# A change to a kernel

A Trainium2 kernel in Tile. Each change is traced through the code before it is run; then its result is given, and at the end why.

## The inputs

From the reference program:

~~~python
D_MODEL = 1024
BATCH = 1
SEQ = 512
DEPTH = 1
N_META = 16
BLOCK_Q = 128
RMS_EPS = 1e-6
MLA_HEADS = 16
MLA_Q_RANK = 256
MLA_KV_RANK = 128
MLA_NOPE_DIM = 64
MLA_ROPE_DIM = 32
MLA_V_DIM = 64
MLA_WIDTH = MLA_HEADS * MLA_V_DIM
MLA_SCALE = 1.0 / math.sqrt(MLA_NOPE_DIM + MLA_ROPE_DIM)
ROPE_THETA = 10000.0
FOX_HEADS = 16
FOX_HEAD_DIM = 64
FOX_WIDTH = FOX_HEADS * FOX_HEAD_DIM
FOX_SCALE = 1.0 / math.sqrt(FOX_HEAD_DIM)
IN_SPLITS = (MLA_Q_RANK, MLA_KV_RANK, MLA_ROPE_DIM, MLA_WIDTH,
             FOX_WIDTH, FOX_WIDTH, FOX_WIDTH, FOX_HEADS, FOX_WIDTH,
             D_MODEL, D_MODEL)
IN_WIDTH = sum(IN_SPLITS)
kernel_name = 'hybrid_mla_fox_gated_merge'
_drawn_inputs = setup_inputs
def setup_inputs(seed: int = 0) -> dict:
    key = jax.random.key(seed)
    ks = jax.random.split(key, 13)
    f32 = jnp.float32
    def gain(k, n):
        return 1.0 + 0.1 * jax.random.normal(k, (DEPTH, n), f32)
    def dense(k, fan_in, fan_out):
        return jax.random.normal(k, (DEPTH, fan_in, fan_out), f32) * fan_in ** -0.5
    return {
        'x': jax.random.normal(ks[0], (BATCH, SEQ, D_MODEL), f32),
        'meta_tokens': jax.random.normal(ks[1], (N_META, D_MODEL), f32),
        'pre_norm_g': gain(ks[2], D_MODEL),
        'w_in': dense(ks[3], D_MODEL, IN_WIDTH),
        'fox_forget_b': jax.random.uniform(ks[4], (DEPTH, FOX_HEADS), f32, 1.0, 4.0),
        'mla_q_norm_g': gain(ks[5], MLA_Q_RANK),
        'mla_kv_norm_g': gain(ks[6], MLA_KV_RANK),
        'w_uq': dense(ks[7], MLA_Q_RANK, MLA_HEADS * (MLA_NOPE_DIM + MLA_ROPE_DIM)),
        'w_ukv': dense(ks[8], MLA_KV_RANK, MLA_HEADS * (MLA_NOPE_DIM + MLA_V_DIM)),
        'w_br_mla': dense(ks[9], MLA_WIDTH, D_MODEL),
        'w_br_fox': dense(ks[10], FOX_WIDTH, D_MODEL),
        'w_out': dense(ks[11], D_MODEL, D_MODEL),
        'post_norm_g': gain(ks[12], D_MODEL),
    }
def setup_inputs(seed=0):
    import zlib
    import numpy as np
    out = dict(_drawn_inputs(seed))
    spreads = {}
    factors = {}
    for name, (base, spread) in spreads.items():
        noise = np.random.default_rng([zlib.crc32(name.encode()), seed]).standard_normal(out[name].shape)
        drawn = base * np.exp(spread * noise) if base else spread * noise
        out[name] = __import__('jax').numpy.asarray(drawn.astype(out[name].dtype))
    for name, factor in factors.items():
        out[name] = (out[name] * factor).astype(out[name].dtype)
    return out
~~~

## The kernel

This version passes the check below. Parts that the changes do not touch are left out, as marked.

~~~python
import math
from contextlib import ExitStack, nullcontext
import numpy as np
import concourse.bass as bass
import concourse.tile as tile
from concourse import mybir
from concourse.masks import make_identity
from concourse._compat import with_exitstack
F32 = mybir.dt.float32
F32R = mybir.dt.float32r
F16 = mybir.dt.float16
BF16 = mybir.dt.bfloat16
I32 = mybir.dt.int32
# ... lines 14 to 16 left out
PSUM = bass.MemoryType.PSUM
DRAM = bass.MemoryType.DRAM
D = 1024
S = 512
META = 16
L = S + META
NH = 16
KD = D // 128
EPS = 1e-6
R_Q = 256
R_KV = 128
NOPE = 64
ROPE = 32
HD = 64
THETA = 10000.0
O_CQ, O_ZM, O_FQ, O_FK, O_FV, O_F, O_ZF, O_GA, O_GB = 0, 416, 1440, 2464, 3488, 4512, 4528, 5552, 6576
NSM = R_Q + R_KV + ROPE + NH
SC_MLA = 1.0 / math.sqrt(NOPE + ROPE)
SC_FOX = 4.0 / math.sqrt(HD)
# ... lines 36 to 38 left out
SF_STEP = 272
PN_STEP = 5
HALF = 272
# ... lines 42 to 44 left out
def f32(ap):
    return ap.bitcast(F32)
@with_exitstack
def block_kernel(ctx: ExitStack, tc: tile.TileContext, x, meta_tokens, pre_norm_g, w_in, fox_forget_b,
# ... lines 49 to 53 left out
    win = w_in[0].rearrange("(k p) f -> p k f", p=128)
    wout = w_out[0].rearrange("(k p) f -> p k f", p=128)
    wbr = [w_br_mla[0].rearrange("(k p) f -> p k f", p=128), w_br_fox[0].rearrange("(k p) f -> p k f", p=128)]
    wuq = w_uq[0].rearrange("(k p) f -> p k f", p=128)
    wukv = w_ukv[0]
    const = ctx.enter_context(tc.tile_pool(name="const", bufs=1))
    dram = ctx.enter_context(tc.tile_pool(name="dram", bufs=1, space=DRAM))
    ident = const.tile([128, 128], F32, tag="ident", name="ident")
    make_identity(nc, ident)
# ... lines 63 to 68 stand in the diff
    nc.gpsimd.memset(spread, 2.0 ** -14)
    su = const.tile([128, 16], F32, tag="su", name="su")
    padp = ctx.enter_context(tc.tile_pool(name="padp", bufs=1, side="right"))
    pad = padp.tile([128, 40], F32, tag="pad", name="pad")
    c_dram = dram.tile([NH, L], F32, tag="cdram", name="c_dram")
    qpe_dram = dram.tile([NH, 2, 2, 16, S], F32, tag="qpedram", name="qpe_dram")
    wp = ctx.enter_context(tc.tile_pool(name="wp", bufs=3))
    UP = 16
    uid = [0]
    written, sums_out = [False], []
    behind, lead, exps, held, first, halved, lowered = [], [], [], [], [], {}, {}
    def dma(out, src, start=None):
        with tc.issue_after(sums_out[0]) if written[0] and sums_out else nullcontext():
            ins = (start or nc.sync.dma_start)(out=out, in_=src)
# ... lines 83 to 85 left out
    def mm(*a, **k):
        nc.tensor.matmul(*a, **k)
    def tps(*a):
        nc.tensor.transpose(*a)
    def split_lo(eng, lo, src, hi):
        return eng.tensor_tensor(out=lo, in0=src, in1=f32(hi), op=ALU.subtract)
    loads, more = [0], [None]
    def mla_room():
        return more[0].tile([128, 640], F32, tag="wm", name=f"wraw{uid[0]}", bufs=1)
    def wload(srcs, room=None):
        uid[0] += 1
        u = uid[0]
# ... lines 98 to 104 stand in the diff
        else:
            raw = wp.tile([128, 1024], F32, tag="wraw", name=f"wraw{u}")
        n = 0
        parts = []
        for src in srcs:
            dims = src.shape[1:]
            w = int(np.prod(dims))
            names = "abcd"[: len(dims)]
            pat = f"p ({' '.join(names)}) -> p {' '.join(names)}"
            rv = raw[:, n : n + w].rearrange(pat, **{c: d for c, d in zip(names, dims)})
            dma(rv, src)
# ... lines 116 to 122 stand in the diff
        return [wp.tile([128, 1088], F32R, tag=tag, name=f"{a}{u}", bufs=n)[:, up : up + 1024] for a in ("w", "wl")]
    def half_rooms(u):
        w = wp.tile([128, 1088], F32R, tag="w", name=f"w{u}", bufs=4)
        return w[:, 0:512], w[:, 512:1024]
    def wsplit(ld, up=0):
        u, raw, parts, n = ld
        if n > 512:
            wh, wl = room_of(u, up)
        else:
            wh, wl = half_rooms(u)
        with tc.issue_after(behind[0]) if behind else nullcontext(), tc.high_priority(offset=first[0]) if first else nullcontext():
            nc.scalar.copy(wh[:, :n], raw[:, :n])
        with tc.issue_after(held[0]) if held else nullcontext():
            split_lo(low[0], wl[:, :n], raw[:, :n], wh[:, :n])
# ... lines 137 to 139 left out
    def weights(srcs, wrap, up=0):
        st = {}
        def load():
            if "l" not in st:
                st["l"] = wload(srcs())
        def get():
            load()
            return wrap(wsplit(st["l"], up))
        get.load = load
        return get
    scp = ctx.enter_context(tc.tile_pool(name="scp", bufs=6))
    scale_bank, on, junk = [None], [nc.vector], []
    def scales(ws):
        st = {}
        def peak(j):
            raw = ws[j].load()[1]
            if "sc" not in st:
                st["sc"] = scp.tile([128, 16], F32, tag="sc", name=f"sc{ws[0].src and uid[0]}")
            mp = st["sc"][:, 0:2].bitcast(BF16)[:, j : j + 1]
            if on[0] is nc.scalar:
                with nc.allow_low_precision("a bound that becomes a power of two"):
                    tc.keep_in_program_order(nc.scalar.activation(junk[0], raw, AF.Abs, accum_out=mp))
            else:
                tc.keep_in_program_order(nc.vector.tensor_reduce(out=mp, in_=raw, op=ALU.max, axis=AX.X, apply_absolute_value=True))
        def run_():
            if "done" in st:
                return
            st["done"] = True
            for w in ws:
                w.peak()
            sc, n = st["sc"], len(ws)
            ps = scale_bank[0](f"scale{uid[0]}")[:, 0:n]
            mm(ps, spread, sc[:, 0:2].bitcast(BF16)[:, 0:n], start=True, stop=True)
            t, inv, r = (sc[:, o : o + n] for o in (3, 7, 11))
            with tc.high_priority(offset=200):
                nc.vector.tensor_scalar(out=t.bitcast(I32), in0=ps.bitcast(I32), scalar1=0x7F800000, scalar2=0x00800000,
                                        op0=ALU.bitwise_and, op1=ALU.bitwise_or)
                nc.vector.reciprocal(inv, t)
                nc.gpsimd.tensor_scalar(out=r, in0=t, scalar1=su[:, 5:6], scalar2=1.0, op0=ALU.mult, op1=ALU.mult)
            for j, w in enumerate(ws):
                w.s, w.r = inv[:, j : j + 1], r[:, j : j + 1]
        for j, w in enumerate(ws):
            w.scale, w.at = run_, j
            w.lift = lambda j=j: peak(j)
    class Halved:
        def __init__(self, src, room=None):
            self.src, self.room, self.ld, self.seen, self.scale, self.made = src, room, None, False, None, None
        def load(self):
            if self.ld is None:
                self.ld = wload([self.src()], self.room)
            return self.ld
        def peak(self):
            if not self.seen:
                self.seen = True
                self.lift()
        def __call__(self):
# ... lines 196 to 201 left out
            room = wp.tile([128, 1088], F32R, tag="w", name=f"w{u}", bufs=4)
            hi, lo = (room.bitcast(F16)[:, o : o + 1024] for o in (0, 1024))
# ... lines 204 to 213 left out
    def by_k(part, nk):
        h, l = (t.rearrange("p (k f) -> p k f", k=nk) for t in part)
        return (lambda k: h[:, k, :]), (lambda k: l[:, k, :])
# ... lines 217 to 230 left out
    def unit(name, getw, act, nk, sls, done, banks=None):
        st = {}
        out = []
        def prep():
            if "w" not in st:
                st["w"] = getw()
            return True
        for i, sl in enumerate(sls):
            n = sl.stop - sl.start
            for k in range(nk):
                def fn(i=i, sl=sl, k=k, n=n):
                    if "b" not in st:
                        st["b"] = prep()
                        for load in getattr(out[0][1], "nxt", ()):
                            load()
                    if k == 0:
                        st["ps"] = (banks or acc)(f"{name}{i}")
                    ps = st["ps"][:, :n]
                    (wh, wl), (ah, al) = st["w"], act(k)
                    for q, (w, a) in enumerate(((wh, ah), (wh, al), (wl, ah))):
                        mm(ps, w(k), a[:, sl], start=(k == 0 and q == 0), stop=(k == nk - 1 and q == 2))
                    if k == nk - 1:
                        done(i, ps)
                out.append((3 * n / 2.4, fn))
        out[0][1].prep = prep
        if hasattr(getw, "load"):
            out[0][1].load = getw.load
        if isinstance(getw, Halved):
            out[0][1].halved = getw
        return out
    keybank = [None]
    REAL = [slice(META, L)]
    ALLT = [slice(0, HALF), slice(HALF, L)]
    def u_act(k):
        return hTh[:, k, :], hTl[:, k, :]
    def cq_act(k):
# ... lines 267 to 272 stand in the diff
        for _, fn in steps:
            fn()
    fctx = ExitStack()
    hlp = fctx.enter_context(tc.tile_pool(name="hlp", bufs=2))
    fx = fctx.enter_context(tc.tile_pool(name="fx", bufs=1))
    KP = [fx.tile([128, L], F32R, tag=n, name=n) for n in ("KPH", "KPL")]
    nc.vector.memset(f32(KP[1]), 0.0)
    hls = {}
    def hl_done(key, n, w, getw=None):
        def done(i, ps):
            if i == 0:
                hls[key] = hlp.tile([128, 2, n], F32R, tag=f"hl{key[0]}", name="hl" + "".join(map(str, key)))
            hl = hls[key]
            o = w * i
            w_ = min(w, n - o)
            with tc.high_priority(offset=30), tc.issue_after(normed[0]) if key == ("q", 0, 0) else nullcontext():
                hi, lo = hl[:, 0, o : o + w_], hl[:, 1, o : o + w_]
                halved[key, i] = (nc.scalar.activation(hi, ps, AF.Copy, scale=getw.r) if getw else nc.scalar.copy(hi, ps)).ins
            with tc.high_priority(offset=30):
                lowered[key, i] = (nc.vector.scalar_tensor_tensor(out=lo, in0=ps, scalar=getw.r, in1=f32(hi), op0=ALU.mult,
# ... lines 293 to 303 stand in the diff
        pa1 = ph.enter_context(tc.tile_pool(name="pa1", bufs=1))
        pal = lctx.enter_context(tc.tile_pool(name="pal", bufs=1, side="right"))
        ppt = ph.enter_context(tc.tile_pool(name="ppt", bufs=2, space=PSUM))
        pps = ph.enter_context(tc.tile_pool(name="pps", bufs=2, space=PSUM, side="right"))
        warm = pa1.tile([1, 16], F32, tag="warm", name="warm")
        nc.scalar.activation(warm[:, 0:1], eps_t[0:1, 0:1], AF.Sqrt)
        hts = {}
        halves = (slice(0, 512), slice(512, D))
        def load_h(t):
            pool, tag = (wp, "wraw") if t < 3 else (pa, "ht")
            hts[t] = pool.tile([128, D], F32, tag=tag, name=f"ht{t}")
# ... lines 315 to 317 left out
            elif t < 4:
                nc.sync.dma_start(hts[t], x2[128 * t : 128 * t + 128])
            else:
                nc.sync.dma_start(hts[t][0:META], meta_tokens)
        load_h(0)
        g8 = pa1.tile([KD, 128], F32, tag="g8", name="g8")
        nc.sync.dma_start(g8, pre_norm_g[0].rearrange("(k p) -> k p", p=128))
        gcol = pa1.tile([128, KD], F32, tag="gcol", name="gcol")
# ... lines 326 to 342 left out
        gq = pa1.tile([128, R_Q + R_KV], F32, tag="gq", name="gq")
        nc.sync.dma_start(gq[:, 0:R_Q], mla_q_norm_g[0:1].broadcast_to([128, R_Q]))
        nc.sync.dma_start(gq[:, R_Q:], mla_kv_norm_g[0:1].broadcast_to([128, R_KV]))
        rt = pa1.tile([128, 5, 4, 16], F32, tag="rt", name="rt")
# ... lines 347 to 352 left out
        def rstd(dst, ss, n, epsc, rows, pin=lambda ins: ins):
# ... lines 354 to 356 left out
        hns, sts, pts0, squared = {}, {}, {}, {}
        def squares(t, pin):
            rows = 128 if t < 4 else META
            ht = hts[t]
            hn = hns[t] = pa.tile([128, D], F32, tag="hn", name=f"hn{t}", bufs=3)
            st1 = sts[t] = pa.tile([128, 16], F32, tag="st1", name=f"st1_{t}")
            if t == 0:
                for i, sl in enumerate(halves):
                    pin(nc.scalar.activation(hn[:, sl], ht[:, sl], AF.Square, accum_out=st1[:, 2 + i : 3 + i]))
                pin(nc.vector.tensor_scalar(out=st1[:, 0:1], in0=st1[:, 2:3], scalar1=1.0 / D, scalar2=EPS, op0=ALU.mult,
                                            op1=ALU.add))
                pin(nc.scalar.activation(st1[:, 1:2], st1[:, 3:4], AF.Sqrt, bias=st1[:, 0:1], scale=1.0 / D))
                pin(nc.vector.reciprocal(st1[:, 1:2], st1[:, 1:2]))
            else:
                pin(nc.scalar.activation(hn[:rows], ht[:rows], AF.Square, accum_out=st1[:rows, 0:1]))
                rstd(st1[:rows, 1:2], st1[:rows, 0:1], D, 0, rows, pin)
        def scaled(t, pin):
            rows = 128 if t < 4 else META
            for sl in halves if t == 0 else [slice(0, D)]:
                pin(nc.vector.tensor_scalar(out=hns[t][:rows, sl], in0=hts[t][:rows, sl], scalar1=sts[t][:rows, 1:2],
                                            scalar2=None, op0=ALU.mult))
        def turn(t, which=range(2)):
            rows = 128 if t < 4 else META
            for half in which:
                pt = acc(f"pt{t}_{half}").rearrange("p (a b) -> p a b", a=4) if t in (1, 4) else \
                    ppt.tile([128, 4, 128], F32, tag="pt", name=f"pt{t}_{half}")
                pts0[t, half] = pt
                for kk in range(4):
                    k = 4 * half + kk
                    tps(pt[:, kk, :rows], hns[t][:rows, 128 * k : 128 * k + 128], ident[:rows, :rows])
        def turned(t, lo, ks, pin):
# ... lines 388 to 396 stand in the diff
        def turned_all(t):
            rows, d0 = (128, META + 128 * t) if t < 4 else (META, 0)
            for half in range(2):
                um = pa.tile([128, 4, 16], F32, tag="um", name=f"um{t}_{half}")
                ks, ts = slice(4 * half, 4 * half + 4), slice(d0, d0 + rows)
                nc.vector.tensor_tensor(out=um, in0=pts0[t, half][:, :, :rows], op=ALU.mult,
# ... lines 403 to 422 stand in the diff
            if t not in psms:
                psms[t] = acc("psm4") if t == 4 else pps.tile([128, 512], F32, tag="psm", name=f"psm{t}")
            rows = 128 if t < 4 else META
            ts = slice(d0, d0 + rows)
            for k in ks:
                for q, (u, w) in enumerate(((uTh, wsh), (uTl, wsh), (uTh, wsl))):
                    if q in which:
                        mm(psms[t][:rows, q0:NSM], u[:, k, ts], w[:, k, q0:], start=(k == 0 and q == 0),
                           stop=(k == KD - 1 and q == 2))
        def back(t):
            rows, d0, q0 = (128, META + 128 * t, 0) if t < 4 else (META, 0, R_Q)
            psm = psms[t]
            sm = pa.tile([128, NSM], F32, tag="sm", name=f"sm{t}")
            st2 = pa.tile([128, 16], F32, tag="st2", name=f"st2_{t}")
# ... lines 437 to 443 stand in the diff
                for cs in range(2):
                    nc.vector.tensor_tensor(out=tm[i][:rows, cs], in0=psm[:rows, k0 + 16 * i : k0 + 16 * i + 16],
                                            in1=rt[:rows, t, 2 * i + cs], op=ALU.mult)
# ... lines 447 to 453 stand in the diff
            return sm
        def latent(t, sm):
            rows, d0, q0 = (128, META + 128 * t, 0) if t < 4 else (META, 0, R_Q)
            k0 = R_Q + R_KV
            pc = pps.tile([128, 4, 128], F32, tag="pc", name=f"pc{t}", bufs=1)
            i0 = q0 // 128
            for i in range(i0, 3):
                tps(pc[:, i, :rows], sm[:rows, 128 * i : 128 * i + 128], ident[:rows, :rows])
            tps(pc[0 : ROPE + NH, 3, :rows], sm[:rows, k0:NSM], ident[:rows, :rows])
            ds = slice(d0, d0 + rows)
            with tc.high_priority(offset=60):
                nc.scalar.copy(cTh[:, i0:3, ds], pc[:, i0:3, :rows])
                nc.scalar.copy(KP[0][0:ROPE, ds], pc[0:ROPE, 3, :rows])
                nc.scalar.activation(fT[:, ds], pc[ROPE : ROPE + NH, 3, :rows], AF.Identity, bias=fb)
                split_lo(nc.vector, cTl[:, i0:3, ds], pc[:, i0:3, :rows], cTh[:, i0:3, ds])
                split_lo(nc.vector, KP[1][0:ROPE, ds], pc[0:ROPE, 3, :rows], KP[0][0:ROPE, ds])
        order = tc.manual_schedule(engines={mybir.EngineType.PE})
        ph.enter_context(order)
        pin = tc.keep_in_program_order
        free = lambda ins: ins
        spun = acc("spun")
        for _ in range(10):
# ... lines 476 to 491 stand in the diff
        squares(1, pin)
        scaled(1, pin)
        for c in range(3):
            pin(small_hi(c, nc.gpsimd.tensor_copy))
        turned(0, 0, range(KD), pin)
        small(0, (0,), range(2))
        turn(1)
        turned(0, 1, range(KD), pin)
        pin(small_lo(0, nc.gpsimd))
        turned(1, 0, range(KD), pin)
        turned(1, 1, range(KD), pin)
        pin(small_hi(3, nc.scalar.copy))
        small(0, (1,), range(2))
        small(0, (0, 1), range(2, 6))
        small(1, (0, 1), range(6))
        small(0, (0, 1), range(6, KD))
# ... lines 508 to 515 stand in the diff
        scaled(4, pin)
        squares(3, pin)
        scaled(3, pin)
        small(0, (2,))
        sms = {0: back(0)}
        turn(2)
        turn(4)
# ... lines 523 to 566 stand in the diff
        nc.scalar.activation(fa[:, 0], fa[:, 0], AF.Exp, scale=-1.0)
# ... lines 568 to 584 stand in the diff
        with tc.issue_after(halved[("k", 1, 0), 1]):
            nc.scalar.activation(pad[0:1, 0:1], eps_t[0:1, 0:1], AF.Exp)
        nc.sync.dma_start(c_dram, fa[:, 0])
    scale_bank[0] = acc
# ... lines 589 to 609 stand in the diff
        def bank(tag):
            return lambda name: stp.tile([128, 512], F32, tag=tag, name=name)
        def ov_bank(name):
            return ovp.tile([128, 512], F32, tag="ov", name=name)
        def two(tag):
            return lambda name: bank(tag + name[-1])(name)
        keybank[0] = lambda name: bank("b0")(name) if name[-1] == "0" else acc(name)
        cb = [[thp.tile([128, L], F32, tag="th", name=f"cb{n}{h}") for h in range(2)] for n in "pm"]
        QP = ac.tile([128, S], F32R, tag="QP", name="QP")
        maskt = ac.tile([128, L + 16], BF16, tag="maskt", name="maskt")
        junk.append(ac.tile([128, 1024], BF16, tag="junk", name="junk"))
        on[0] = nc.scalar
        nc.gpsimd.memset(maskt, 0.0)
        nc.gpsimd.affine_select(out=maskt[:, 400:L], in_=maskt[:, 400:L], pattern=[[-1, 128]], base=0,
                                channel_multiplier=1, compare_op=ALU.is_ge, fill=NEG)
        pn = [ac.tile([128, n, 2, 128], F16, tag=f"pn{g}", name=f"pn{g}") for g, n in enumerate((17, 9))]
        ptt = ac.tile([128, 18, 512], F16, tag="pt", name="pt")
# ... lines 627 to 632 left out
        gT = []
# ... lines 634 to 637 left out
        def q_mla(pr):
            ld = []
            def load():
                if not ld:
                    ld.append(wload([wuq[:, :, 192 * pr : 192 * pr + 192], wukv[:, 256 * pr : 256 * pr + 256]], mla_room))
            def get():
                load()
                u, raw, _, _ = ld[0]
# ... lines 646 to 662 left out
        def pe_unit(g):
            def room():
# ... lines 665 to 676 left out
            def half(xi, ws=None):
# ... lines 678 to 685 left out
            for xi in range(2):
                get = (lambda: half(1)) if xi else weights(srcs, lambda ws: half(0, ws))
                def done(i, ps, xi=xi):
# ... lines 689 to 692 left out
            def rest(x):
                tt, rr = room()[1], results(x)
                with nullcontext() if g else tc.issue_after(masks[0]):
                    nc.gpsimd.tensor_tensor(out=tt[:, x], in0=tt[:, x], in1=tt[:, 3 - x], op=(ALU.subtract, ALU.add)[x])
                hi, lo = rr[:, 0], rr[:, 1]
                nc.gpsimd.tensor_copy(hi.bitcast(F32R), tt[:, x])
                split_lo(nc.gpsimd, lo.bitcast(F32R), tt[:, x], hi)
# ... lines 700 to 709 left out
            return out, rest, store
        mw = {}
        def k_mla(pr):
            return unit(f"mk{pr}", lambda: by_k(mw[pr][2], 1), ckv_act, 1, ALLT, hl_done(("k", 0, pr), L, HALF), two("b"))
        vsc = {}
        def v_unit(br, pr):
            st = {}
            if br == 0:
# ... lines 718 to 724 stand in the diff
                    st["ps"] = ps
                sc = st["sc"]
                nc.vector.tensor_reduce(out=sc[:, i : i + 1], in_=ps, op=ALU.max, axis=AX.X, apply_absolute_value=True)
                if i == 0:
                    return
                nc.vector.tensor_scalar(out=sc[:, 2:3], in0=sc[:, 0:1], scalar1=sc[:, 1:2], scalar2=None, op0=ALU.max)
                nc.vector.tensor_single_scalar(out=sc[:, 2:3].bitcast(I32), in_=sc[:, 2:3].bitcast(I32),
                                               scalar=0x7F800000, op=ALU.bitwise_and)
# ... lines 733 to 739 stand in the diff
                    nc.gpsimd.tensor_scalar(out=sc[:, 4:5], in0=sc[:, 2:3], scalar1=1.0 / PSCALE, scalar2=None, op0=ALU.mult)
                lead = st["ps"][:, 0:META]
                nc.scalar.activation(vh[:, 0, 0:64].rearrange("p (r c) -> p r c", c=32)[:, :, 0:META],
                                     lead.unsqueeze(1).broadcast_to([128, 2, META]), AF.Copy, scale=sc[:, 3:4])
                parts = [(vh[:, 0, 64 : 64 + META], lead, vh[:, 0, 0:META])]
                for q, p in enumerate((st["ps"][:, META:], ps)):
                    p = p.rearrange("p (j c) -> p j c", c=128)
                    hi, lo = (vh[:, 4 * q + 1 : 4 * q + 5].rearrange("p (j l) c -> p j l c", l=2)[:, :, l] for l in range(2))
                    nc.scalar.activation(hi, p, AF.Copy, scale=sc[:, 3:4])
                    parts.append((lo, p, hi))
                for lo, p, hi in parts:
                    nc.vector.scalar_tensor_tensor(out=lo, in0=p, scalar=sc[:, 3:4], in1=hi, op0=ALU.mult, op1=ALU.subtract)
# ... lines 752 to 754 left out
            return unit(f"v{br}{pr}", get, act, nk, ALLT, done, two("c")), [(0, tr)]
        sils = {}
        def z_unit(br, pr):
            w = win_w((O_ZM, O_ZF)[br], pr)
            def done(i, pz):
                sil = aw.tile([128, S], F32, tag="sil", name=f"sil{br}{pr}")
# ... lines 761 to 768 left out
            room = ov_bank if br and not pr else None
            return unit(f"z{br}{pr}", w, u_act, KD, REAL, done, room)
        def attention(br, pr):
            scale = (SC_MLA, SC_FOX)[br]
# ... lines 773 to 775 left out
            def sets(h, b, c0, w):
                hs = slice(64 * h, 64 * h + 64)
                qs, ks = slice(128 * b, 128 * b + 128), slice(c0, c0 + w)
# ... lines 779 to 805 left out
            def scores():
# ... lines 807 to 810 left out
                for rooms, parts in (([acc, acc], ((1, 0, 272, 0), (3, 0, CUT, 272))),
# ... lines 812 to 814 left out
                    own = []
# ... lines 816 to 827 left out
            def exponentials(bs):
                with tc.high_priority(offset=60):
                    for b in bs:
                        for h in range(2):
                            sf = sf_of(h, b)
                            exps[b // 3] = nc.scalar.activation(sf, sf, AF.Exp, bias=sums["nb"][:, h, b : b + 1],
                                                                scale=-1.0, accum_out=sums["su"][:, h, b : b + 1]).ins
# ... lines 835 to 837 left out
            def norm(g):
                def fn():
                    b0, nb_ = GRP[g][0], len(GRP[g])
                    su, ri = (sums[t][:, :, b0 : b0 + nb_] for t in ("su", "ri"))
# ... lines 842 to 847 left out
                    src = sfs[g][:, :, 0 : SF_STEP * nb_].rearrange("p h (b c) -> p h b c", b=nb_)[:, :, :, 0:META]
# ... lines 849 to 851 left out
                    hi, lo, hi2 = (dst[:, :, :, 32 * i : 32 * i + META] for i in range(3))
# ... lines 853 to 855 left out
                    def parts(b, h):
                        sf = sf_of(h, b)[:, META:].rearrange("p (j c) -> p j c", c=128)
                        t0 = PN_STEP * (b % 3) + 1
                        hi, lo = (pn[g][:, t0 : t0 + 2 * b + 2, h].rearrange("p (j l) c -> p j l c", l=2)[:, :, i]
                                  for i in range(2))
                        return sf, hi, lo, sums["ri"][:, h, b : b + 1]
                    def high(b, h):
                        sf, hi, _, rib = parts(b, h)
                        normed[:] = [nc.scalar.activation(hi, sf, AF.Copy, scale=rib).ins]
                    def lower(b, h):
                        sf, hi, lo, rib = parts(b, h)
                        nc.vector.scalar_tensor_tensor(out=lo, in0=sf, scalar=rib, in1=hi, op0=ALU.mult, op1=ALU.subtract)
                    early = three_first and g == 0
# ... lines 869 to 908 left out
        def masked_bias():
            for h in range(2):
                plain, masked = cb[0][h], cb[1][h]
                with tc.issue_after(lead[0]) if lead else nullcontext():
                    nc.gpsimd.tensor_copy(masked[:, 0:META], plain[:, 0:META])
                    masks[:] = [nc.gpsimd.affine_select(out=masked[:, META:].rearrange("p (b c) -> p b c", c=128),
                                            in_=plain[:, META:].rearrange("p (b c) -> p b c", c=128),
                                            pattern=[[0, 4], [-1, 128]], base=0, channel_multiplier=1,
                                            compare_op=ALU.is_ge, fill=NEG).ins]
# ... lines 918 to 921 left out
        def feed(br, pr):
            q = (q_mla, q_fox)[br](pr)
            k = (k_mla, k_fox)[br](pr)
            v, vts[br, pr] = v_unit(br, pr)
            return q, k, v
        def ahead(steps):
            fns = [fn for _, fn in steps if hasattr(fn, "load")]
            for n, fn in enumerate(fns):
                fn.nxt = [f.load for f in fns[n + 1 : n + 4] if not hasattr(f, "halved")]
# ... lines 931 to 937 stand in the diff
        feeds = {n: feed(*stages[n]) for n in range(1, len(stages))}
        last_gates = [gate_unit() for _ in range(3)]
        tail = gate_unit()
        after = [gate_unit() for _ in range(2)]
        def halves_of(units):
            ws = [u[0][1].halved for u in units]
            scales(ws)
            return ws
        sets = [halves_of(((tail, *after) if n + 1 == len(stages) else zs[pr + 1]) if not br else feeds[n + 2] if n + 2 < len(stages) else last_gates)
                for n, (br, pr) in enumerate(stages)]
        first_z = halves_of(zs[0])
        def call(*fns):
            return [(0, fn) for fn in fns]
        def peaks(ws, engine):
            on[0] = engine
            for w in ws:
                w.peak()
        def after_keys(w, pr):
            behind[:] = [halved[("k", 0, pr), 1]]
            w()
            behind.clear()
        def loads_of(ws):
            return call(*[w.load for w in ws])
        fills, middles = [], []
        for si, (br, pr) in enumerate(stages):
            last = si + 1 == len(stages)
            ws = sets[si]
            if br == 1:
                za, zb = zs[pr]
                q, k, v = feeds[si + 1]
                fill = (vts[br, pr] if pr else begun) + za + q + zb[:3] + k + zb[3:5] + v + call(ws[0]) + zb[5:] + call(lambda ws=ws, p=stages[si + 1]: after_keys(ws[1], p[1]))
                middles.append([])
            else:
                q, k, v = last_gates if last else feeds[si + 1]
                if last:
                    fill = vts[br, pr] + q + k + v[:2] + call(ws[0].scale, ws[0]) + v[2:] + call(ws[1])
                else:
                    fill = vts[br, pr] + q + k[:KD] + v[:4] + call(ws[0].scale, ws[0]) + v[4:8] + call(lambda n=si + 1: peaks(sets[n][2:], nc.vector)) + v[8:] + call(ws[1]) + k[KD:]
                middles.append([sets[si - 1][2]])
            if br and si:
                fill += sum(map(loads_of, sets[si + 2 : si + 3]), [])
            if si == 5:
                pe, rest1, _ = pe_unit(1)
# ... lines 981 to 988 stand in the diff
        for r in (64, 32, 96):
            nc.sync.dma_start(f32(KP[0][r : r + ROPE]), f32(KP[0][0:ROPE]))
# ... lines 991 to 1002 stand in the diff
        run(opening[-4:])
        behind.clear()
        late = []
        for si, (br, pr) in enumerate(stages):
            last = si + 1 == len(stages)
            sc, n0, n1, va = attention(br, pr)
            fill = fills[si]
            sc()
# ... lines 1011 to 1017 stand in the diff
                low[0] = nc.vector
                for ahead_ in [fn.prep for _, fn in fill[5:] if hasattr(fn, "prep")][:2]:
                    first[:] = [60]
                    with tc.issue_after(whole[0]):
                        ahead_()
                    first.clear()
                low[0] = nc.gpsimd
                n1()
                for w in sets[0]:
                    w.peak()
                run(fill[5:9])
                for w in sets[1] + sets[2]:
                    w.load()
                run(fill[9:])
            else:
                if si == 1:
                    stores(2, 4)
                run(fill[:3])
                if si == 2:
                    stores(4, 8)
                run(fill[3:5])
# ... lines 1039 to 1081 left out
    more[0], cycle[0], on[0] = None, 0, nc.vector
    fctx.close()
    cctx.close()
    low[0] = nc.vector
    with ExitStack() as mg:
# ... lines 1087 to 1090 left out
        HK = KD // 2
# ... lines 1092 to 1110 left out
        def py(i, br):
            def get():
                return by_k(wunit([wbr[br][:, :, 128 * i : 128 * i + 128]])[0], KD)
            def done(_, ps):
# ... lines 1115 to 1122 left out
        def tsum(n, half):
            ks = slice(2 * half, 2 * half + 2)
# ... lines 1125 to 1136 left out
        lo_, up = slice(0, 256), slice(256, 512)
# ... lines 1138 to 1146 left out
        def pair_py(i, br):
# ... lines 1148 to 1154 left out
            room = []
            def take(src):
                if not room:
                    uid[0] += 1
                    hl = room_of(uid[0], UP)
# ... lines 1160 to 1225 left out
        scale_bank[0] = bank_s
# ... lines 1227 to 1230 left out
        for i in range(HK):
# ... lines 1232 to 1239 left out
            if i == 0:
                for n, (q, c) in enumerate(((0, 0), (0, 1), (1, 1), (1, 0))):
                    for half in range(2):
                        k0 = HK * q + 2 * half
# ... lines 1244 to 1249 left out
        for n, i in enumerate(PAIRED):
# ... lines 1251 to 1256 left out
            elif n >= 4:
                done = n // 2 if n < 7 else HK
# ... lines 1259 to 1286 left out
        pin = tc.keep_in_program_order
# ... lines 1288 to 1301 left out
        def squares_of(src, t, n, w=512):
# ... lines 1303 to 1306 left out
        def scaled_g(t, sl, src=None):
# ... lines 1308 to 1364 left out
    half = ROPE // 2
# ... lines 1366 to 1394 left out
~~~

## The check

Each version is built for the chip and then run in the instruction-level simulator with its race detector on. The run must end, and the outputs must be finite and agree with the reference within bounds. A version can fail by a data race, a semaphore race, a deadlock, NaN or inf, wrong values, a read of memory that it has not written, or a refusal by the build. The simulator fills memory that was never written with NaN and refuses most reads of bytes that still belong to an earlier tile. Tile gives a tile its slot at its first write; tiles of one tag take their slots in the order in which the code first writes them, while other ready work may be reordered; a deadlock over slots is found when the kernel is built.

## Change 1, to the kernel above

~~~diff
--- before.py
+++ after.py
@@ -63,6 +63,7 @@
     eps_t = const.tile([128, 32], F32, tag="eps", name="eps_t")
     nc.gpsimd.memset(eps_t[:, 0:1], EPS)
     nc.gpsimd.memset(eps_t[:, 1:2], 4.0 * EPS)
+    nc.gpsimd.memset(eps_t[:, 2:3], 0.5)
     uTh, uTl = [const.tile([128, KD, L], F32R, tag=f"token{n}", name=n) for n in ("uTh", "uTl")]
     hTh, hTl = (const.tile([128, KD, ROW16 + L - META], F16, tag=f"token{n}", name=n)[:, :, ROW16 - META :] for n in ("hTh", "hTl"))
     spread = const.tile([128, 128], BF16, tag="spread", name="spread")
@@ -98,7 +99,7 @@
         loads[0] += room is None
         if room is not None:
             raw = room()
-        elif more[0] is not None and loads[0] % 7 > 4:
+        elif cycle[0] and loads[0] % 7 > 4:
             raw = more[0].tile([128, 1024], F32, tag="wraw2", name=f"wraw{u}")
         elif cycle[0] and loads[0] % cycle[0] < 2:
             raw = f32(wp.tile([128, 1088], F32R, tag="wb", name=f"wraw{u}", bufs=2)[:, 0:1024])
@@ -116,7 +117,7 @@
             parts.append((n, w))
             n += w
         return u, raw, parts, n
-    low, rooms, cycle = [nc.gpsimd], [0], [5]
+    low, rooms, cycle = [nc.gpsimd], [0], [0]
     def room_of(u, up=0):
         rooms[0] += 1
         tag, n = ("wb", 2) if rooms[0] % 3 == 0 else ("w", 4)
@@ -267,6 +268,12 @@
         return cTh[:, k, :], cTl[:, k, :]
     def ckv_act(k):
         return cTh[:, 2, :], cTl[:, 2, :]
+    def plain_w(off, i, up=0):
+        get = weights(lambda: [win[:, :, off + 128 * i : off + 128 * i + 128]], lambda w: by_k(w[0], KD), up)
+        get.r = eps_t[:, 2:3]
+        return get
+    def both_act(k):
+        return uTh[:, k, :], uTl[:, k, :]
     def win_w(off, i, room=None):
         return Halved(lambda: win[:, :, off + 128 * i : off + 128 * i + 128], room)
     def run(steps):
@@ -293,11 +300,11 @@
                                                                   op1=ALU.subtract) if getw else split_lo(nc.vector, lo, ps, hi)).ins
         return done
     def q_fox(pr):
-        w = win_w(O_FQ, pr)
-        return unit(f"fq{pr}", w, u_act, KD, REAL, hl_done(("q", 1, pr), S, S, w))
+        w, act = (win_w(O_FQ, pr), u_act) if pr else (plain_w(O_FQ, 0), both_act)
+        return unit(f"fq{pr}", w, act, KD, REAL, hl_done(("q", 1, pr), S, S, w))
     def k_fox(pr):
-        w = win_w(O_FK, pr)
-        return unit(f"fk{pr}", w, u_act, KD, ALLT, hl_done(("k", 1, pr), L, HALF, w), keybank[0])
+        w, act = (win_w(O_FK, pr), u_act) if pr else (plain_w(O_FK, 0, UP), both_act)
+        return unit(f"fk{pr}", w, act, KD, ALLT, hl_done(("k", 1, pr), L, HALF, w), keybank[0])
     lctx = ExitStack()
     with ExitStack() as ph:
         pa = ph.enter_context(tc.tile_pool(name="pa", bufs=2))
@@ -388,9 +395,9 @@
             rows, d0 = (128, META + 128 * t) if t < 4 else (META, 0)
             for k in ks:
                 src = pts0[t, k // 4][:, k % 4, :rows]
-                hi, gk = (uTh if t < 2 else hTh)[:, k, d0 : d0 + rows], gcol[:, k : k + 1]
+                hi, gk = uTh[:, k, d0 : d0 + rows], gcol[:, k : k + 1]
                 if lo:
-                    pin(nc.vector.scalar_tensor_tensor(out=uTl[:, k, d0 : d0 + rows], in0=src, scalar=gk, in1=f32(hi) if t < 2 else hi,
+                    pin(nc.vector.scalar_tensor_tensor(out=uTl[:, k, d0 : d0 + rows], in0=src, scalar=gk, in1=f32(hi),
                                                        op0=ALU.mult, op1=ALU.subtract))
                 else:
                     pin(nc.scalar.activation(hi, src, AF.Copy, scale=gk))
@@ -403,20 +410,13 @@
                                         in1=gcol[:, ks].unsqueeze(2).broadcast_to([128, 4, rows]))
                 nc.scalar.copy(uTh[:, ks, ts], um)
                 split_lo(nc.vector, uTl[:, ks, ts], um, uTh[:, ks, ts])
-                nc.gpsimd.tensor_copy(hTh[:, ks, ts], um)
-                nc.gpsimd.tensor_tensor(out=hTl[:, ks, ts], in0=um, in1=hTh[:, ks, ts], op=ALU.subtract)
-        def widened(t, half, lo):
-            ks, ts = slice(4 * half, 4 * half + 4), slice(META + 128 * t, META + 128 * t + 128)
-            if lo:
-                nc.gpsimd.tensor_copy(hTl[:, ks, ts], f32(uTl[:, ks, ts]))
-            else:
-                nc.gpsimd.tensor_copy(uTh[:, ks, ts], hTh[:, ks, ts])
         def narrowed(t):
-            ts = slice(META + 128 * t, META + 128 * t + 128)
-            rest = pa.tile([128, D], F32, tag="hn", name=f"rest{t}", bufs=3).rearrange("p (k s) -> p k s", k=KD)
-            nc.gpsimd.tensor_copy(hTh[:, :, ts], f32(uTh[:, :, ts]))
-            nc.gpsimd.tensor_tensor(out=rest, in0=f32(uTh[:, :, ts]), in1=hTh[:, :, ts], op=ALU.subtract)
-            nc.gpsimd.tensor_tensor(out=hTl[:, :, ts], in0=rest, in1=f32(uTl[:, :, ts]), op=ALU.add)
+            n, d0 = (128, META + 128 * t) if t < 4 else (META, 0)
+            ts = slice(d0, d0 + n)
+            rest = pa.tile([128, D], F32, tag="hn", name=f"rest{t}", bufs=3)[:, 0 : KD * n].rearrange("p (k s) -> p k s", k=KD)
+            nc.scalar.activation(hTh[:, :, ts], f32(uTh[:, :, ts]), AF.Copy, scale=su[:, 2:3])
+            for out, u, op, x in ((rest, uTh, ALU.subtract, hTh[:, :, ts]), (hTl[:, :, ts], uTl, ALU.add, rest)):
+                nc.vector.scalar_tensor_tensor(out=out, in0=f32(u[:, :, ts]), scalar=su[:, 2:3], in1=x, op0=ALU.mult, op1=op)
         psms = {}
         def small(t, which, ks=range(KD)):
             d0, q0 = (META + 128 * t, 0) if t < 4 else (0, R_Q)
@@ -437,7 +437,7 @@
             k0 = R_Q + R_KV
             both = [(a, b, i) for a, b, i in ((0, R_Q, 0), (R_Q, k0, 1)) if a >= q0]
             for a, b, i in both:
-                squared[t] = nc.scalar.activation(sm[:rows, a:b], psm[:rows, a:b], AF.Square, scale=su[:rows, 3 + i : 4 + i],
+                squared[t] = nc.scalar.activation(sm[:rows, a:b], psm[:rows, a:b], AF.Square, scale=(b - a) ** -0.5,
                                                   accum_out=st2[:rows, i : i + 1]).ins
             tm = [pa.tile([128, 2, 16], F32, tag="tm", name=f"tm{t}"), psm[:, NSM : NSM + 32].rearrange("p (c f) -> p c f", c=2)]
             for i in range(2):
@@ -447,7 +447,7 @@
             nc.vector.tensor_tensor(out=sm[:rows, k0 : k0 + 32].rearrange("p (a b) -> p a b", a=2), in0=tm[0][:rows],
                                     in1=tm[1][:rows], op=ALU.add)
             rstd(st2[:rows, 2 + both[0][2] : 4], st2[:rows, both[0][2] : 2], 1, 0, rows)
-            nc.scalar.activation(sm[:rows, k0 + 32 :], psm[:rows, k0 + 32 : NSM], AF.Copy, scale=su[:rows, 1:2])
+            nc.scalar.copy(sm[:rows, k0 + 32 :], psm[:rows, k0 + 32 : NSM])
             for a, b, i in both:
                 nc.vector.scalar_tensor_tensor(out=sm[:rows, a:b], in0=psm[:rows, a:b], scalar=st2[:rows, 2 + i : 3 + i],
                                                in1=gq[:rows, a:b], op0=ALU.mult, op1=ALU.mult)
@@ -476,16 +476,15 @@
             mm(spun, KP[1][:, 0:128], KP[1][:, 0:512], start=True, stop=True)
         gps = ppt.tile([128, 4, 128], F32, tag="pt", name="gps")
         tps(gps[:, 0, 0:KD], g8, ident[0:KD, 0:KD])
+        mm(gps[:, 1, 0:1], spread[0:KD], su[0:KD, 8:9].bitcast(BF16)[:, 0:1], start=True, stop=True)
         squares(0, pin)
         scaled(0, pin)
-        mm(gps[:, 1, 0:1], spread[0:KD], su[0:KD, 8:9].bitcast(BF16)[:, 0:1], start=True, stop=True)
-        pin(nc.vector.tensor_single_scalar(out=su[:, 0:1].bitcast(I32), in_=gps[:, 1, 0:1].bitcast(I32), scalar=0x7F800000,
-                                           op=ALU.bitwise_and))
-        pin(nc.vector.tensor_scalar(out=su[:, 1:2], in0=su[:, 0:1], scalar1=2.0 ** -100, scalar2=32.0, op0=ALU.max, op1=ALU.mult))
-        pin(nc.vector.reciprocal(su[:, 2:3], su[:, 1:2]))
-        pin(nc.vector.tensor_scalar(out=gcol, in0=gps[:, 0, 0:KD], scalar1=su[:, 2:3], scalar2=None, op0=ALU.mult))
-        for c, f in ((3, R_Q ** -0.5), (4, R_KV ** -0.5), (5, 0.5)):
-            nc.gpsimd.tensor_scalar(out=su[:, c : c + 1], in0=su[:, 1:2], scalar1=f, scalar2=None, op0=ALU.mult)
+        pin(nc.vector.tensor_copy(gcol, gps[:, 0, 0:KD]))
+        nc.vector.tensor_single_scalar(out=su[:, 0:1].bitcast(I32), in_=gps[:, 1, 0:1].bitcast(I32), scalar=0x7F800000,
+                                       op=ALU.bitwise_and)
+        nc.vector.tensor_scalar(out=su[:, 1:2], in0=su[:, 0:1], scalar1=2.0 ** -100, scalar2=32.0, op0=ALU.max, op1=ALU.mult)
+        nc.vector.reciprocal(su[:, 2:3], su[:, 1:2])
+        nc.gpsimd.tensor_scalar(out=su[:, 5:6], in0=su[:, 1:2], scalar1=0.5, scalar2=None, op0=ALU.mult)
         turn(0)
         for _ in range(4):
             mm(spun, KP[1][:, 0:128], KP[1][:, 0:512], start=True, stop=True)
@@ -508,8 +507,6 @@
         small(1, (0, 1), range(6, KD))
         for c in (1, 2, 3):
             pin(small_lo(c, nc.vector))
-        nc.gpsimd.tensor_scalar(out=rt, in0=rt, scalar1=su[:, 1:2], scalar2=1.0, op0=ALU.mult, op1=ALU.mult)
-        nc.gpsimd.tensor_scalar(out=gq, in0=gq, scalar1=su[:, 1:2], scalar2=1.0, op0=ALU.mult, op1=ALU.mult)
         squares(2, pin)
         scaled(2, pin)
         squares(4, pin)
@@ -523,44 +520,29 @@
         small(1, (2,))
         turned_all(4)
         turned(2, 0, range(KD), free)
-        for half in range(2):
-            widened(2, half, 0)
         turned(2, 1, range(KD), free)
         sms[1] = back(1)
-        narrowed(0)
-        narrowed(1)
         three, first_half, second_half = (0, 1, 2), range(KD // 2), range(KD // 2, KD)
         small(4, three)
         sms[4] = back(4)
         latent(0, sms[0])
         turn(3, (0,))
         turned(3, 0, first_half, free)
-        widened(3, 0, 0)
         turned(3, 1, first_half, free)
         small(2, three, first_half)
         turn(3, (1,))
         turned(3, 0, second_half, free)
-        widened(3, 1, 0)
         turned(3, 1, second_half, free)
-        qk = q_fox(0) + k_fox(0)
-        fq_, fk_ = (fn.halved for _, fn in qk if hasattr(fn, "halved"))
-        scales([fq_, fk_])
         latent(1, sms[1])
         small(2, three, second_half)
-        scale_bank[0] = lambda name: ppt.tile([128, 4, 128], F32, tag="pt", name=name)[:, 0]
-        fq_.scale()
-        for t in (2, 3):
-            for half in range(2):
-                widened(t, half, 1)
-        behind[:] = [squared[1]]
-        qk[0][1].prep()
         sms[2] = back(2)
         small(3, three, first_half)
         latent(4, sms[4])
         small(3, three, second_half)
         sms[3] = back(3)
         latent(2, sms[2])
-        qk[8][1].prep()
+        qk = q_fox(0) + k_fox(0)
+        behind[:] = [squared[1]]
         run(qk[:7])
         latent(3, sms[3])
         nc.scalar.activation(fa[:, 0], fT, AF.Abs)
@@ -568,17 +550,9 @@
         nc.scalar.activation(fa[:, 0], fa[:, 0], AF.Ln, bias=1.0)
         nc.gpsimd.tensor_scalar(out=fa[:, 1], in0=fT, scalar1=-1.0 / SC_FOX, scalar2=0.0, op0=ALU.mult, op1=ALU.max)
         nc.vector.scalar_tensor_tensor(out=fa[:, 1], in0=fa[:, 0], scalar=1.0 / SC_FOX, in1=fa[:, 1], op0=ALU.mult, op1=ALU.add)
-        early = [win_w(O_FV, 0), win_w(O_GB, 0)]
-        scales(early)
-        for w in early:
-            w.load()
-        run(qk[7:13])
-        for w in early:
-            w.peak()
-        early[0].scale()
-        early[0]()
-        run(qk[13:])
-        early[1]()
+        for t in (4, 0, 1, 2, 3):
+            narrowed(t)
+        run(qk[7:])
         with tc.issue_after(lowered[("k", 1, 0), 1]):
             nc.vector.tensor_tensor_scan(out=fa[:, 0], data0=fa[:, 1], data1=fa[:, 2], initial=0.0, op0=ALU.add,
                                          op1=ALU.add)
@@ -589,21 +563,21 @@
     PAIRED = [i + 4 * j for i in range(4) for j in range(2)]
     gates = [(i, br) for br in (1, 0) for i in PAIRED]
     thx = [None]
-    def gate_unit(room=None, w=None):
+    def gate_unit(room=None, own=False):
         i, br = gates.pop(0)
-        w = w or win_w((O_GA, O_GB)[br], i, room)
+        off = (O_GA, O_GB)[br]
+        w, act = (plain_w(off, i), both_act) if own else (win_w(off, i, room), u_act)
         def done(_, ps):
             if len(ths) % 7 > 4:
                 ths[i, br] = thx[0].tile([128, S], F32, tag="thx", name=f"th{i}{br}")
             else:
                 ths[i, br] = thp.tile([128, L], F32, tag="th", name=f"th{i}{br}")[:, 0:S]
             nc.scalar.activation(ths[i, br], ps, AF.Tanh, scale=w.r)
-        return unit(f"pg{i}{br}", w, u_act, KD, REAL, done)
+        return unit(f"pg{i}{br}", w, act, KD, REAL, done)
     with ExitStack() as att:
         att.enter_context(tc.manual_schedule(engines={mybir.EngineType.PE}))
         ac = att.enter_context(tc.tile_pool(name="ac", bufs=1))
         aw = att.enter_context(tc.tile_pool(name="aw", bufs=2))
-        cycle[0] = 7
         more[0] = att.enter_context(tc.tile_pool(name="wx", bufs=2))
         stp = att.enter_context(tc.tile_pool(name="stp", bufs=1, space=PSUM))
         ovp = att.enter_context(tc.tile_pool(name="ovp", bufs=1, space=PSUM))
@@ -718,7 +692,8 @@
                 get = lambda: by_k(mw[pr][3], 1)
                 nk, act = 1, ckv_act
             else:
-                get, nk, act = early[0] if not pr else win_w(O_FV, pr), KD, u_act
+                nk = KD
+                get, act = (win_w(O_FV, pr), u_act) if pr else (plain_w(O_FV, 0, UP), both_act)
             def done(i, ps):
                 if i == 0:
                     st["sc"] = aw.tile([128, 16], F32, tag="vsc", name=f"vsc{br}{pr}", bufs=4)
@@ -733,7 +708,7 @@
                 nc.vector.tensor_scalar(out=sc[:, 2:3], in0=sc[:, 2:3], scalar1=2.0 ** -100, scalar2=2.0 ** -14,
                                         op0=ALU.max, op1=ALU.mult)
                 nc.vector.reciprocal(sc[:, 3:4], sc[:, 2:3])
-                if br:
+                if br and pr:
                     nc.gpsimd.tensor_scalar(out=sc[:, 4:5], in0=sc[:, 2:3], scalar1=get.r, scalar2=2.0 / PSCALE, op0=ALU.mult,
                                             op1=ALU.mult)
                 else:
@@ -931,7 +906,7 @@
         v, vts[1, 0] = v_unit(1, 0)
         pe0, rest0, store0 = pe_unit(0)
         pe_rest = [(0, lambda x=x: rest0(x)) for x in range(2)]
-        g = gate_unit(w=early[1])
+        g = gate_unit(own=True)
         opening = pe0 + v + [(0, in_order)] + g[:4]
         begun = g[4:]
         zs = {pr: (z_unit(1, pr), z_unit(0, pr)) for pr in range(NH // 2)}
@@ -981,8 +956,6 @@
                 fill[20:20] = pe
             fills.append(fill)
         ahead(opening + sum(fills, []) + tail)
-        for w in first_z:
-            w.load()
         run(pe0)
         sums_out[:] = bias(0)
         behind.clear()
@@ -991,12 +964,14 @@
         nc.sync.dma_start(f32(KP[1][64 : 64 + ROPE]), f32(KP[1][0:ROPE]))
         masked_bias()
         lctx.close()
-        gT += [const.tile([128, KD, S], F32, tag=f"tokenuT{n}", name=f"gT{i}") for i, n in enumerate("hl")]
         for w in first_z:
+            w.room = lambda: more[0].tile([128, 1024], F32, tag="wraw2", name=f"wraw{uid[0]}")
+            w.load()
             w.peak()
         run(opening[len(pe0) : -4])
         first_z[0].scale()
         first_z[0]()
+        cycle[0] = 7
         for w in sets[0]:
             w.load()
         behind[:] = [halved[("k", 1, 0), 1]]
@@ -1011,7 +986,9 @@
             for fn in late:
                 fn()
             if si == 0:
-                run(fill[:5])
+                run(begun)
+                gT += [const.tile([128, KD, S], F32, tag=f"tokenuT{n}", name=f"gT{i}") for i, n in enumerate("hl")]
+                run(fill[4:5])
                 run(vts[1, 0] + pe_rest)
                 n0()
                 bias(1)
~~~

### Trace

1. Hunks in order:
   - `eps_t[:, 2:3]` gets 0.5.
   - The `wraw2` branch of `wload` is gated on `cycle[0]`, which now starts at 0.
   - `plain_w` and `both_act` are added: F32R weights against `uTh/uTl`.
   - `q_fox(0)` and `k_fox(0)` use them.
   - `turned` writes only `uTh/uTl`; `turned_all` loses its F16 writes; `widened` goes; `narrowed` writes `hTh/hTl` for every token tile.
   - `back` loses its `su` factors. The `gps` matmul moves up, and `gcol` is a plain copy.
   - The `rt` and `gq` scaling goes.
   - The `early` weights go; `narrowed` runs between `qk[:7]` and `qk[7:]`.
   - Gate 0 and V 0 become plain.
   - `first_z` loads through `wraw2`; `cycle[0] = 7` is set later; `gT` is created after `run(begun)`.

2. Does every consumer see the right scale? Before, `gcol` carried `su[:, 2:3]` = 1/su1, so `psm` was scaled. `back` undid this through su columns 3, 4 and 1 and through `rt` and `gq`. Now `gcol` is g itself. The squares take `(b - a) ** -0.5`, which equals the old constants 256^-0.5 and 128^-0.5 with su1 removed. The forget columns are copied plainly, and rope and gain are unscaled. All the removals correspond.

3. Halved weights use `hTh` at 1/su1 and weights at 1/t, with r = t * su1 * 0.5 from `su[:, 5:6]`, which is still written. The result is half the true value. The plain path multiplies true values by `get.r`, the 0.5 in `eps_t[:, 2:3]`, again half. This matches `SC_FOX = 4.0 / math.sqrt(HD)` and the gate's `AF.Tanh`. For V 0, `if br and pr` is false, so `sc[:, 4:5]` is sc2/PSCALE; the old form was sc2 * r * 2/PSCALE with r half the restoring factor. The scales are equal.

4. `narrowed(t)` for t = 4: n = 16, d0 = 0, `rest` is 8*16 = 128 columns viewed as [128, 8, 16]. For t = 0, n = 128, `ts` is 16:144, `rest` 1024 columns. For t = 3, `ts` is 400:528, ending exactly at L. Tiles 4, 0, 1, 2, 3 cover all 528 columns. The first instruction gives hi = fp16(u*s), the second rest = uTh*s - hi, the third hTl = uTl*s + rest. All operands are SBUF, with one fp32 [128,1] scalar; VectorE and ScalarE accept these. `su[:, 2:3]` is written by the vector reciprocal, under that name, earlier in the code.

5. Does anything read `hTh` before `narrowed`? Readers go through `u_act`: Halved units, gates, Z and later feeds. The four plain units use `both_act`. Q 0 and K 0 run in this phase, and the first `u_act` consumer is `za[0]` at `fill[4:5]`, after `narrowed`. `uTh` is written for t = 0, 1, 2, 3 by `turned` and for 4 by `turned_all`, all before `run(qk[:7])`. No unwritten column is read.

6. PSUM for `gps`: the transpose fills `gps[:, 0, 0:8]`, then the matmul writes `gps[:, 1, 0:1]` with start=True. The Trainium skill's PSUM page says start clears bits over the bank, not data, so the transposed gains stay. Neither accumulates further. `ppt` has 2 slots: gps, then pt0_0, then pt0_1 on the slot of gps. That last one waits for `gcol` and for the unpinned `tensor_single_scalar`, each depending only on earlier PE and vector work. Both readers are traced, so there is no cycle.

7. Is `gT` placed safely? `gT` uses tags `tokenuTh` and `tokenuTl`, bufs=1, the slots of `uTh` and `uTl`. Late readers of `uT` are V 0 and the own gate: `opening` runs V and g[:4], `run(begun)` runs g[4:]. Gate 0 has 8 steps, so all 8 are traced before `gT` exists. `fill[:5]` was begun (4) plus za[0]; the new split runs the same five. Afterwards `both_act` appears nowhere in the printed fills. gT rows are 8*512*4 = 16384 bytes against 16896, so it fits the slot.

8. `plain_w` mechanics: the source is 8*128 = 1024 wide, so `wsplit` uses `room_of`. With up = 16 the view is 16:1040 of 1088. The return of `wsplit` is left out, but `by_k(wunit([...])[0], KD)` is the same idiom. Both operands are F32R, produced by a ScalarE copy and a subtract. `get.load` exists; `isinstance(getw, Halved)` is false, so no unit needs `.scale`. `more[0]` is None while `cycle[0]` is 0, and that branch is not entered.

9. Slots by hand, from printed calls. Two-tile rooms: fq is 1 (`w`), fk 2 (`w`), pe0 appears to be 512 wide (its source lines are left out) and takes half rooms, V is 3 (`wb`), gate 4 (`w`). Raws in `wraw`: fq, fk, then pe0, v and g by `nxt`: three slots, three holders. `first_z` takes both `wraw2` slots.

10. Could the raws of `sets[0]` trap a later room? If loads stand at 5, the three are 6, 7, 8: `wraw2`, `wb`, `wb`. The first waits for `first_z[0]()`, already traced. The `wb` pair waits for V's weights, whose matmuls precede on PE. Gate room 4 takes `w`, so it does not need the `wb` held by those raws; had it, the cycle would close. `w` in first-write order is z0, g, g after fk's and pe0's tiles, whose matmuls are earlier on PE.

11. Next loads 9 to 13 are wraw, wraw, wraw, wraw2, wraw2. Slot z1 is freed by the second early `prep` in stage 0, which is zb. The other waits for `sets[0][0]()`, at the end of that fill, which needs none of these raws. The starting count depends on unseen lines; no cycle follows from printed ones.

12. Other removals: `squared[1]` is set by `back(1)` before `behind` reads it. `scale_bank[0]` is set to `acc` before the first remaining `scales` run. `first_z` gets its room before its only load, and `peak` follows. No printed reference to `early` weights, `widened` or su columns 3 and 4 remains.

13. Weighing: values, writes before reads and tile ends all close. The riskiest new access is the plain gate's read of `uTh` near the creation of `gT`, closed by `run(begun)` standing directly before it. The residual doubt is slot rotation through the left-out load count. The forecast is a pass.

Verdict before the run: it passes the check (chance of passing: 80 in 100).

### Result

The version passed the check.

## Why change 1 passed

A near version deadlocked:

~~~text
DeadlockException: Deadlock detected!
Tile wl4_819 (needed by I-821, InstTensorTensor from kernel.py::92) is waiting for a slot of tag 'wb' of pool 'wp' (bufs=2); all of that tag's slots are held by w4_818, wraw7_815.
Tile wraw17_1610 (needed by I-1611, InstDMACopy from kernel.py::83) is waiting for a slot of tag 'wm' of pool 'wx' (bufs=1); all of that tag's slots are held by wraw8_822.
Tile gT0_992 (needed by I-1000, InstTensorCopy from kernel.py::673) is waiting for a slot of tag 'tokenuTh' of pool 'const' (bufs=1); all of that tag's slots are held by uTh_69.
[cut]
~~~

From that version to this one:

~~~diff
--- before.py
+++ after.py
@@ -100,5 +100,5 @@
         if room is not None:
             raw = room()
-        elif more[0] is not None and loads[0] % 7 > 4:
+        elif cycle[0] and loads[0] % 7 > 4:
             raw = more[0].tile([128, 1024], F32, tag="wraw2", name=f"wraw{u}")
         elif cycle[0] and loads[0] % cycle[0] < 2:
@@ -579,5 +579,4 @@
         ac = att.enter_context(tc.tile_pool(name="ac", bufs=1))
         aw = att.enter_context(tc.tile_pool(name="aw", bufs=2))
-        cycle[0] = 7
         more[0] = att.enter_context(tc.tile_pool(name="wx", bufs=2))
         stp = att.enter_context(tc.tile_pool(name="stp", bufs=1, space=PSUM))
@@ -967,4 +966,5 @@
         lctx.close()
         for w in first_z:
+            w.room = lambda: more[0].tile([128, 1024], F32, tag="wraw2", name=f"wraw{uid[0]}")
             w.load()
             w.peak()
@@ -972,4 +972,5 @@
         first_z[0].scale()
         first_z[0]()
+        cycle[0] = 7
         for w in sets[0]:
             w.load()
~~~

The weak place is the two-slot tag `wb`. `room_of` sends every third room there, and a room needs both slots, one for `w` and one for `wl`. The rooms run fq(0), fk(0), V(0), so V(0) gets `wb`. The message agrees: `w4_818` holds one slot, and `wl4_819` waits because `wraw7_815` holds the other.

By the code, loads 1 to 5 are fq, fk, pe0, V and the own gate. In the near version `cycle[0]` was already 7 when `first_z` loaded. Load 5, the gate, took a `wraw2` slot, load 6 took the second, and load 7 (7 % 7 = 0 < 2) took `wb`. By the load order that raw is the second `first_z` weight. It is freed only by its conversion, whose scale comes from a matmul that PE issues after V's. V's matmuls need `wl4`, so the cycle closes. The `wm` and `gT0` waits are likely behind it.

Here `cycle[0]` stays 0 until after `first_z[0]()`, so V's and the gate's raws go to `wraw`. `w.room` puts both `first_z` raws in `wraw2`, filling its two slots. Raws first reach `wb` with loads 7 and 8, from `sets[0]`, after V's room was taken and its matmuls were written.

On a chip. No chip run of this version is shown, and a pass in the simulator leaves that open.

The trace in hindsight. Steps 9 and 10 decided it: V on `wb`, both `first_z` raws in `wraw2`, loads 7 and 8 on `wb` only after V.

Step 8 is false: "`more[0]` is None while `cycle[0]` is 0". `more[0]` is set when `wx` opens, while `cycle[0]` stays 0 until after `first_z[0]()`. The branch is skipped because it now tests `cycle[0]`.

Step 11 is false: "at the end of that fill". `zb[5:]`, three steps, and `after_keys` follow `call(ws[0])`.

Step 13 named the gate's read of `uTh` near the creation of `gT` as the riskiest access and left slot rotation as the residual doubt; the near run failed on that rotation, at `wb`.

Step 9's half rooms for pe0 and step 11's order of preps rested on left-out lines. The result settles the open slot rotation for this build; ids `wraw7` and `wl4` support the count of five loads.

To carry over. When a change moves which pool tag weight loads use, count loads and rooms in code order, and check that no raw takes a slot of a two-slot tag before the pair whose matmuls must come first on PE.
